# A change to a kernel

A Trainium2 kernel in Tile. Each change is traced through the code before it is run; then its result is given, and at the end why.

## The inputs

From the reference program:

~~~python
D_MODEL = 2048
BATCH = 1
SEQ = 256
DEPTH = 1
GLA_HEADS = 4
GLA_DK = D_MODEL // 2 // GLA_HEADS
GLA_DV = D_MODEL // GLA_HEADS
GLA_QK_W = GLA_HEADS * GLA_DK
GLA_V_W = GLA_HEADS * GLA_DV
GLA_LOWRANK = 16
GLA_GATE_NORM = 16.0
GLA_CHUNK = 64
DIL_PATTERNS = ((128, 1), (512, 4), (2048, 16))
DIL_SLOTS = 8
DIL_HEAD_DIM = 128
DIL_W = DIL_SLOTS * DIL_HEAD_DIM
DIL_STEPS = 128
DIL_BLOCK = 128
N_DIL_HEADS = len(DIL_PATTERNS) * DIL_SLOTS
REL_BUCKETS = 32
REL_MAX_DIST = 2048
D_FF = -(-8 * D_MODEL // (3 * 256)) * 256
RMS_EPS = 1e-6
NEG_INF = -1e30
D_IN = 2 * GLA_QK_W + 2 * GLA_V_W + GLA_LOWRANK + 3 * len(DIL_PATTERNS) * DIL_W + 2 * D_MODEL
kernel_name = "hybrid_gla_dilated_gated_merge"
_first_inputs = setup_inputs
_narrow_inputs = setup_inputs
~~~

The reference program's inputs, by name, type and shape:

~~~text
x: float32 [1, 256, 2048]
attn_norm: float32 [1, 2048]
w_in: float32 [1, 2048, 19472]
w_gk_up: float32 [1, 16, 1024]
b_gk: float32 [1, 1024]
gla_norm: float32 [1, 512]
b_gate: float32 [1, 4096]
w_branch_gla: float32 [1, 2048, 2048]
w_branch_dil: float32 [1, 1024, 2048]
w_out: float32 [1, 2048, 2048]
ffn_norm: float32 [1, 2048]
w_ffn_in: float32 [1, 2048, 11264]
w_ffn_out: float32 [1, 5632, 2048]
rel_bias: float32 [32, 24]
final_norm: float32 [2048]
~~~

## The kernel

This version passes the check below. Parts that the changes do not touch are left out, as marked.

~~~python
import math
from collections import deque
from contextlib import ExitStack
import concourse.bass as bass
import concourse.tile as tile
from concourse import mybir
from concourse.masks import make_identity
from concourse._compat import with_exitstack
F32 = mybir.dt.float32
F32R = mybir.dt.float32r
AF = mybir.ActivationFunctionType
ALU = mybir.AluOpType
AX = mybir.AxisListType
P = 128
D = 2048
S = 256
FF = 5632
KT = D // P
EPS = 1e-6
DILS = (1, 4, 16)
NEG = -1e30
C_Q, C_K, C_V, C_G, C_LR, C_DIL = 0, 1024, 2048, 4096, 6144, 6160
C_GA = C_DIL + 9 * 1024
C_GB = C_GA + D
class HiLo:
    def __init__(self, tiles):
        self.t = [t.rearrange("p (a w q) -> p a w q", a=2, w=2) for t in tiles]
    def hi(self, j):
        return self.t[j // 2][:, j % 2, 0]
    def lo(self, j):
        return self.t[j // 2][:, j % 2, 1]
    def both(self, j):
        return self.t[j // 2][:, j % 2].rearrange("p w q -> p (w q)")
class Job:
    def __init__(self, kind, w, row0, nkt, col0, ncols, ktu, acts, evac, pre=None, pairs=None):
        self.pairs = pairs
        self.kind, self.w, self.row0, self.nkt = kind, w, row0, nkt
        self.col0, self.ncols, self.ktu = col0, ncols, ktu
        self.acts, self.evac, self.pre = acts, evac, pre or {}
@with_exitstack
def trunk_layer(ctx: ExitStack, tc: tile.TileContext, x, attn_norm, w_in, w_gk_up, b_gk, gla_norm,
                b_gate, w_branch_gla, w_branch_dil, w_out, ffn_norm, w_ffn_in, w_ffn_out, rel_bias,
                final_norm, onehot, out):
    nc = tc.nc
    x, w_in, w_gk_up, out = x[0], w_in[0], w_gk_up[0], out[0]
    w_branch_gla, w_branch_dil, w_out = w_branch_gla[0], w_branch_dil[0], w_out[0]
    w_ffn_in, w_ffn_out = w_ffn_in[0], w_ffn_out[0]
    const = ctx.enter_context(tc.tile_pool(name="const", bufs=1))
    ring = ctx.enter_context(tc.tile_pool(name="ring", bufs=1))
    blk = ctx.enter_context(tc.tile_pool(name="blk", bufs=1))
    psum = ctx.enter_context(tc.tile_pool(name="psum", bufs=1, space=bass.MemoryType.PSUM))
    dram = ctx.enter_context(tc.tile_pool(name="dram", bufs=1, space=bass.MemoryType.DRAM))
    ctx.enter_context(tc.manual_schedule())
    def ps_acc():
        return psum.tile([P, 512], F32, name="acc", tag="acc", bufs=4)
    def ps_a():
        return psum.tile([P, 1024], F32, name="psa", tag="psa", bufs=1)
    def ps_b():
        return psum.tile([P, 512], F32, name="psb", tag="psb", bufs=2)
    def ps_pair(i):
        if i < 2:
            return [ps_acc(), ps_acc()]
        if i == 3:
            return [ps_b(), ps_b()]
        t = ps_a()
        return [t[:, 0:512], t[:, 512:1024]]
    def block(tag, i, dt=F32):
        return blk.tile([P, 1024], dt, name=f"{tag}{i}", tag=f"{tag}{i}", bufs=1)
    def hl_block(tag, i):
        return HiLo([block(tag, j, F32R) for j in (i, i + 1)])
    def split_act(hl, src):
        for i in range(2):
            act(hl.t[i][:, :, 0], src[:, 2 * i:2 * i + 2], AF.Copy)
        for i in range(2):
            nc.vector.tensor_sub(hl.t[i][:, :, 1], src[:, 2 * i:2 * i + 2], hl.t[i][:, :, 0].bitcast(F32))
    NRAW, LA = 3, 4
    SETS = {AF.Ln: "natural_log_exp_and_others", AF.Exp: "natural_log_exp_and_others",
            AF.Silu: "silu_and_others", AF.Sigmoid: "sigmoid_and_others"}
    table = [None]
    def need(func):
        if SETS[func] != table[0]:
            table[0] = SETS[func]
            nc.scalar.preload_act_table_set(table[0])
    def act(o, i, func, **kw):
        if func in SETS:
            need(func)
        nc.scalar.activation(o, i, func, **kw)
    need(AF.Ln)
    grow = const.tile([16, P], F32, name="grow")
    nc.scalar.dma_start(grow, attn_norm[0].rearrange("(a p) -> a p", p=P))
    rows = const.tile([20, P], F32, name="rows")
    for r0, v, n in ((0, ffn_norm[0], 16), (16, gla_norm[0], 4)):
        nc.scalar.dma_start(rows[r0:r0 + n], v.rearrange("(a p) -> a p", p=P))
    xb = []
    units, subs, jobs = [], [], []
    def load_x(tag, i0):
        tiles = []
        for c in range(4):
            t = block(tag, i0 + c).rearrange("p (a f) -> p a f", a=2)
            nc.sync.dma_start(t, x[:, c * 512:(c + 1) * 512].rearrange("(a p) f -> p a f", p=P))
            tiles.append(t)
        return tiles
    ident = const.tile([P, P], F32, name="ident")
    make_identity(nc, ident)
    epst = const.tile([P, 1], F32, name="epst")
    nc.vector.memset(epst, EPS)
    def add(job):
        jobs.append(job)
        job.subs = []
        job.units = []
        u1 = 0
        while u1 < job.nkt:
            u0, k = u1, 2 if not jobs[1:] and u1 < 4 else min(job.ktu, job.nkt - u1)
            u1 += k
            unit = dict(job=job, k0=u0, k=k, raw=None)
            units.append(unit)
            ns = 2 if k * job.ncols > 1024 else 1
            step = -(-k // ns)
            for s0 in range(0, k, step):
                sub = dict(job=job, unit=unit, s0=s0, k0=u0 + s0, k=min(step, k - s0), idx=len(job.subs),
                           first=s0 == 0)
                job.subs.append(sub)
                subs.append(sub)
        for i, s in enumerate(job.subs):
            s["last"] = i == len(job.subs) - 1
    def dma(unit):
        job = unit["job"]
        k, n = unit["k"], job.ncols
        unit["raw"] = ring.tile([P, 2048], F32, name="raw", tag="raw", bufs=NRAW)
        r0 = job.row0 + unit["k0"] * P
        nc.sync.dma_start(unit["raw"][:, :k * n].rearrange("p (a n) -> p a n", a=k),
                          job.w[r0:r0 + k * P, job.col0:job.col0 + n].rearrange("(a p) n -> p a n", p=P))
    def split(sub):
        n, k = sub["job"].ncols, sub["k"]
        src = sub["unit"]["raw"][:, sub["s0"] * n:(sub["s0"] + k) * n]
        if sub["job"] is jobs[-1] and sub["idx"] > LA:
            wh, wl = (block("h", 2 * (sub["idx"] - LA) + i, F32R) for i in range(2))
        else:
            wh = ring.tile([P, 1024], F32R, name="wh", tag="wh", bufs=LA + 1)
            wl = ring.tile([P, 1024], F32R, name="wl", tag="wl", bufs=LA + 1)
        act(wh[:, :k * n], src, AF.Copy)
        nc.vector.tensor_sub(wl[:, :k * n], src, wh[:, :k * n].bitcast(F32))
        sub["w"] = [t[:, :k * n].rearrange("p (a n) -> p a n", a=k) for t in (wh, wl)]
    def mains(sub, only=None, part=None):
        job = sub["job"]
        n = job.ncols
        wh, wl = sub["w"]
        if not hasattr(job, "acc"):
            if job.pairs or job.kind == "G":
                job.banks = [b for i in job.pairs or [0] for b in ps_pair(i)]
                if job.kind == "F":
                    job.acc = [job.banks[j // 2][:, (j % 2) * 256:(j % 2) * 256 + 256] for j in range(n // P)]
                else:
                    job.acc = [b[:, :n] if job.kind == "T" else b for b in job.banks]
            elif n <= 256:
                t = ps_acc()
                job.acc = [t[:, 0:256], t[:, 256:512]]
                job.banks = [t]
            elif job.kind == "F":
                job.banks = [ps_acc(), ps_acc()]
                job.acc = [job.banks[j // 2][:, (j % 2) * 256:(j % 2) * 256 + 256] for j in range(n // P)]
            else:
                job.banks = [ps_acc(), ps_acc()]
                job.acc = [b[:, :n] for b in job.banks]
        per_bank = max(1, len(job.acc) // len(job.banks))
        for kk in range(sub["k"]):
            ki = sub["k0"] + kk
            hl, aj = job.acts(ki)
            hi, lo = hl.hi(aj), hl.lo(aj)
            first, last = ki == 0, ki == job.nkt - 1
            if job.kind == "G":
                for j in range(n // P):
                    nc.tensor.matmul(job.acc[j], wh[:, kk, j * P:(j + 1) * P], hl.both(aj), start=first,
                                     stop=last, skip_group_check=True)
                    nc.tensor.matmul(job.acc[j][:, 0:S], wl[:, kk, j * P:(j + 1) * P], hi, start=False,
                                     stop=last, skip_group_check=True)
                continue
            if job.kind == "F":
                groups = [[(wh[:, kk, j * P:(j + 1) * P], hi), (wh[:, kk, j * P:(j + 1) * P], lo),
                           (wl[:, kk, j * P:(j + 1) * P], hi)] for j in range(n // P)]
            else:
                groups = [[(hi[:, a * P:(a + 1) * P], wh[:, kk]), (hi[:, a * P:(a + 1) * P], wl[:, kk]),
                           (lo[:, a * P:(a + 1) * P], wh[:, kk])] for a in range(2)]
            for j, g in enumerate(groups):
                if only not in (None, j):
                    continue
                for i, (st, mv) in enumerate(g):
                    dst = job.acc[j]
                    if part is not None:
                        dst, mv = job.banks[1 + part][:, 0:S], mv[:, part * S:part * S + S]
                    nc.tensor.matmul(dst, st, mv, start=first and i == 0 and j % per_bank == 0,
                                     stop=last and i == 2, skip_group_check=True)
    queue = deque()
    def advance(n=1):
        for _ in range(n):
            if not queue:
                return
            try:
                next(queue[0][1])
                queue[0][2] ^= 1
            except StopIteration:
                queue.popleft()
                return
    def idle(n):
        for _ in range(2 * n + 1):
            yield
    def push(tag, gen):
        queue.append([tag, gen, 0])
    def drain(tag):
        while any(t == tag for t, _, _ in queue):
            advance()
    def col_rstd(name, ss, n):
        p, w = ss.shape
        v = const.tile([p, w], F32, name=f"v_{name}", tag=f"v_{name}")
        r = const.tile([p, w], F32, name=f"r_{name}", tag=f"r_{name}")
        t = const.tile([p, w], F32, name=f"t_{name}", tag=f"t_{name}")
        nc.vector.tensor_scalar(v, ss, 1.0 / n, EPS, op0=ALU.mult, op1=ALU.add)
        act(t, v, AF.Ln)
        act(r, t, AF.Exp, scale=-0.5)
        nc.vector.tensor_mul(t, r, r)
        nc.vector.scalar_tensor_tensor(t, t, -0.5, v, op0=ALU.mult, op1=ALU.mult)
        nc.vector.scalar_tensor_tensor(r, t, 1.5, r, op0=ALU.add, op1=ALU.mult)
        return r
    def row_bcast(name, r):
        pt = ps_b()
        for a in range(2):
            nc.tensor.transpose(pt[:, a * P:(a + 1) * P], r[:, a:a + 1].to_broadcast([P, P]), ident)
        R = const.tile([P, S], F32, name=name)
        nc.scalar.copy(R, pt[:, :S])
        return R
    def scale_split(hl, pt, gcol, js=range(4)):
        for j in js:
            act(hl.hi(j), pt[j], AF.Copy, scale=gcol[:, j:j + 1])
        for j in js:
            nc.vector.scalar_tensor_tensor(hl.lo(j), pt[j], gcol[:, j:j + 1], hl.hi(j).bitcast(F32),
                                           op0=ALU.mult, op1=ALU.subtract)
    def quarters(t):
        return [t[:, j * S:(j + 1) * S] for j in range(4)]
    def to_blocks(tiles, gcol, hl, js, pt):
        for j in js:
            for a in range(2):
                nc.tensor.transpose(pt[j][:, a * P:(a + 1) * P], tiles[:, a, j * P:(j + 1) * P], ident)
        yield
        scale_split(hl, pt, gcol, js)
    hT, x1T = [], []
    def acts_of(blocks):
        return lambda ki: (blocks[ki // 4], ki % 4)
    env = {}
    def fold(job, dst, R=None):
        n = len(job.acc)
        for j in range(n):
            t = const.tile([P, S], F32, name="fold", tag="fold", bufs=2)
            act(t, job.acc[j][:, S:2 * S], AF.Copy)
            nc.vector.tensor_add(dst[:, j], job.acc[j][:, 0:S], t)
        if R:
            nc.vector.tensor_mul(dst, dst, env[R][:, None, :].to_broadcast([P, n, S]))
    def scaled(job, dst, R):
        if job.kind == "G":
            fold(job, dst, R)
            return
        for i, b in enumerate(job.banks):
            nc.vector.tensor_mul(dst[:, 2 * i:2 * i + 2], b.rearrange("p (a t) -> p a t", a=2),
                                 env[R][:, None, :].to_broadcast([P, 2, S]))
    def view(key, slot, a, fresh=True):
        if key not in env:
            env[key] = block("z", slot).rearrange("p (a t) -> p a t", a=a)
        return env[key]
    gctx = ExitStack()
    gtmp = gctx.enter_context(tc.tile_pool(name="gtmp", bufs=1))
    wgk = gtmp.tile([17, 1024], F32, name="wgk")
    nc.gpsimd.dma_start(wgk[0:16], w_gk_up)
    nc.gpsimd.dma_start(wgk[16:17], b_gk)
    lrn = gtmp.tile([P, 2, 16], F32, name="lrn")
    lrT = gtmp.tile([17, S], F32, name="lrT")
    nc.vector.memset(lrT, 1.0)
    inside = gtmp.tile([P, 2 * S], F32, name="inside")
    nc.vector.memset(inside, 1.0)
    nc.vector.memset(inside[:, ::64], 0.0)
    def g_chunk(lo, hi, slots, base):
        def go(job):
            for a in range(2):
                c = lo
                while c < hi:
                    sc = env["rstd"][:, a:a + 1]
                    if c >= 1024:
                        act(lrn[:, a], job.acc[a][:, c - lo:hi - lo], AF.Copy, scale=sc)
                        c = hi
                        continue
                    j = c // 512
                    e = min(hi, (j + 1) * 512)
                    g = view(("g", base + j), slots[j], 2)
                    act(g[:, a, c - j * 512:e - j * 512], job.acc[a][:, c - lo:e - lo],
                                         AF.Silu, scale=sc)
                    c = e
        return go
    def evac_t(key, slot, then=None):
        def go(job):
            v = view(key, slot, 2)
            for a in range(2):
                act(v[:, a], job.acc[a], AF.Copy, scale=env["rstd"][:, a:a + 1])
            if then:
                then()
        return go
    def evac_zf(key, slot):
        def go(job):
            scaled(job, view(key, slot, 4), "R")
        return go
    oglaHL = {}
    def gla_lr():
        yield
        pt = ps_b()
        for a in range(2):
            nc.tensor.transpose(pt[0:16, a * P:(a + 1) * P], lrn[:, a], ident)
        yield
        nc.scalar.copy(lrT[0:16], pt[0:16, :S])
    def gla_head(h, half):
# ... lines 317 to 323 left out
        gk = gtmp.tile([P, 2, S], F32, name="gk", tag="gk")
        ge = gtmp.tile([P, 2, S], F32, name="ge", tag="ge")
        pb = gtmp.tile([P, 2, S], F32, name="pb", tag="pb")
        act(ge, pu, AF.Abs)
        act(ge, ge, AF.Exp, scale=-1.0)
# ... lines 329 to 336 left out
        qe = gtmp.tile([P, 2, S], F32, name="qe", tag="qe")
        ke = gtmp.tile([P, 2, S], F32, name="ke", tag="ke")
        kd = gtmp.tile([P, 2, S], F32, name="kd", tag="kd")
        bl = gtmp.tile([P, 2, 4], F32, name="bl", tag="bl")
        el = gtmp.tile([P, 2, 4], F32, name="el", tag="el")
        sA = gtmp.tile([P, 3, P], F32, name="sA", tag="sA")[:, 0:2]
        mA = gtmp.tile([P, 3, P], F32, name="mA", tag="mA")[:, 0:2]
        nc.vector.tensor_copy(bl, pb[:, :, 63::64])
        act(qe, pb, AF.Exp, scale=1.0 / 16.0)
        act(ke, pb, AF.Exp, scale=-1.0 / 16.0)
# ... lines 347 to 351 left out
        act(kd, kd, AF.Exp, scale=1.0 / 16.0)
# ... lines 353 to 362 left out
        vh = gtmp.tile([P, 2, 512], F32R, name="vh", tag="vh")
        vl = gtmp.tile([P, 2, 512], F32R, name="vl", tag="vl")
# ... lines 365 to 368 left out
        first = True
        for o, st, mv, m in ((0, ke[:, :, 0:128], qe[:, :, 0:128], 128),
                             (128, ke[:, :, 128:256], qe[:, :, 128:256], 128),
                             (256, sA, mA, 128),
                             (384, kd[:, :, 0:64], qe[:, :, 64:128], 64),
                             (448, kd[:, :, 128:192], qe[:, :, 192:256], 64)):
# ... lines 375 to 379 left out
        at = gtmp.tile([P, 3, P], F32, name="at", tag="at")
# ... lines 381 to 384 left out
        ah = gtmp.tile([P, 3, P], F32R, name="ah", tag="sA")
        al = gtmp.tile([P, 3, P], F32R, name="al", tag="mA")
# ... lines 387 to 397 left out
        ss = gtmp.tile([P, 2], F32, name="ss", tag="ss")
        junk = gtmp.tile([P, 512], F32, name="junk", tag="ge")
# ... lines 400 to 410 left out
        hl = hl_block("o", {2: 4, 3: 6, 0: 0, 1: 2}[h])
# ... lines 412 to 415 left out
    ftab = dram.tile([8, 3, 384], F32, name="ftab")
    def bias_table():
        rb = gtmp.tile([33, 24], F32, name="rb")
        oh = [gtmp.tile([33, 512], F32, name="oh", tag=t) for t in ("qe", "ke", "kd")]
        fs = [gtmp.tile([8, 384], F32, name="fs", tag=t) for t in ("gk", "ge", "at")]
# ... lines 421 to 432 left out
    def open_dil():
        drain("bias")
        drain("B")
        gctx.close()
        env["dp"] = dctx.enter_context(tc.tile_pool(name="dtmp", bufs=1))
        load_bias(0)
        for i in range(2):
            odil.append(HiLo([env["dp"].tile([P, 1024], F32R, name=f"od{i}{j}") for j in range(2)]))
    def load_bias(h):
        if h > 7:
            return
        t = env["T", h] = env["dp"].tile([P, 3, 256], F32, name="T", tag="T", bufs=2)
        f = ftab[:, :]
        nc.scalar.dma_start(t, bass.AP(tensor=f.tensor, offset=f.offset + h * 1152,
                                       ap=[[1, P], [384, 3], [1, 256]]))
    def softmax_rows(s, w, n):
        st = env["dp"].tile([P, 4], F32, name="st", tag="st", bufs=2)
        nc.vector.tensor_reduce(st[:, 0:1], s, AX.XY, ALU.max, negate=True)
        act(s, s, AF.Exp, bias=st[:, 0:1], accum_out=st[:, 1:2])
        nc.vector.reciprocal(st[:, 2:3], st[:, 1:2])
        nc.vector.tensor_scalar(s, s, st[:, 2:3], None, op0=ALU.mult)
    def dil_head(h, r):
        dp = env["dp"]
        T = env["T", h]
# ... lines 457 to 463 left out
        p1 = ps_a()
# ... lines 465 to 468 left out
        s1 = dp.tile([P, 3, 256], F32, name="s1", tag="s1")
# ... lines 470 to 478 left out
        s0 = dp.tile([P, 3, P], F32, name="s0", tag="s0")
# ... lines 480 to 488 left out
        e0 = dp.tile([P, 3, S], F32R, name="e0", tag="e0")
        l0 = dp.tile([P, 3, S], F32R, name="l0", tag="s1")
        e1 = dp.tile([P, 3, P], F32, name="e1", tag="e1")
# ... lines 492 to 501 left out
        vh = dp.tile([P, 3, P], F32R, name="vh", tag="s0")
        vl = dp.tile([P, 3, P], F32R, name="vl", tag="vl")
# ... lines 504 to 514 left out
        hl, j = odil[h // 4], h % 4
        act(hl.hi(j), po[:, :S], AF.Copy)
        nc.vector.tensor_sub(hl.lo(j), po[:, :S], hl.hi(j).bitcast(F32))
    def evac_qk(r, g, w, slot):
        def go(job):
            fold(job, view(("qk", r, g), slot, 4)[:, 2 * w:2 * w + 2], "R")
        return go
    h_acts = acts_of(hT)
    def win(kind, col, n, evac, pre=None):
        add(Job(kind, w_in, 0, KT, col, n, 8 if n <= 256 else 4, h_acts, evac, pre))
    def start_half(tag, heads):
        def go():
            for h in heads:
                push(tag, gla_head(h, tag))
        return go
    c0 = C_G + 1024
    for lo, hi in ((0, 348), (348, 694), (694, 1040)):
        ev = g_chunk(lo, hi, (0, 1), 2)
        if hi == 1040:
            def ev(job, f=ev):
                f(job)
                push("A", gla_lr())
# ... lines 537 to 543 left out
    win("F", C_K, 512, evac_zf(("k", "B"), 8))
    win("F", C_Q, 512, evac_zf(("q", "B"), 9), {0: lambda: drain("A")})
    win("T", C_V, 512, evac_t(("v", 0), 0))
    def after_b():
        start_half("B", (0, 1))()
        push("bias", bias_table())
    win("T", C_V + 512, 512, evac_t(("v", 1), 1, after_b))
    def push_heads(r):
        for h in (2 * r, 2 * r + 1):
            push(f"D{r}", dil_head(h, r))
    def first_heads():
        open_dil()
        push_heads(0)
    for r in range(4):
        for g in range(3):
            base = C_DIL + 3072 * g + 256 * r
            first = {0: lambda r=r: drain(f"D{r - 2}")} if g == 0 else None
            slot = ((2, 3, 4), (8, 0, 1))[r % 2][g]
            win("G", base, 256, evac_qk(r, g, 0, slot), first)
            then = evac_qk(r, g, 1, slot)
            if r % 2 and g == 2:
                def then(job, f=then, r=r):
                    f(job)
                    push_heads(r)
            win("G", base + 1024, 256, then)
        if r % 2 == 0:
            for g in range(3):
                then = (first_heads if r == 0 else lambda: push_heads(2)) if g == 2 else None
                first = {0: lambda r=r: drain("D1" if r else "B")} if g == 1 else None
                win("T", C_DIL + 3072 * g + 2048 + 256 * r, 512,
                    evac_t(("vd", r // 2, g), ((5, 6, 7), (9, 5, 6))[r // 2][g], then), first)
    merged = []
    def gate_bias(key, slot, i, half):
        nc.gpsimd.dma_start(view(key, slot, 2), bass.AP(tensor=b_gate.tensor,
                                                        offset=b_gate.offset + half * D + 512 * i,
                                                        ap=[[0, P], [0, 2], [1, 512]]))
    def evac_gate(key):
        def go(job):
            z = env[key]
            for a in range(2):
                nc.vector.scalar_tensor_tensor(z[:, a], job.acc[a], env["rstd"][:, a:a + 1], z[:, a],
                                               op0=ALU.mult, op1=ALU.add)
            act(z, z, AF.Sigmoid)
        return go
    def turn_block(src, hl):
        yield from idle(1)
        pt = ps_a()
        for j in range(4):
            for a in range(2):
                nc.tensor.transpose(pt[:, j * S + a * P:j * S + a * P + P], src[:, a, j * P:(j + 1) * P], ident)
        yield
        split_act(hl, pt.rearrange("p (j t) -> p j t", j=4))
    def evac_branch(key, i, last):
        def go(job):
            z = env[key]
            for a in range(2):
                nc.vector.tensor_mul(z[:, a], job.acc[a], z[:, a])
                if last:
                    nc.vector.tensor_add(z[:, a], z[:, a], env["ga", i][:, a])
            if last:
                hl = hl_block("z", (4, 6, 8, 0)[i])
                merged.append(hl)
                push("M", turn_block(z, hl))
                for k in (("ga", i), ("gb", i)):
                    del env[k]
        return go
    ogla_acts = lambda ki: (oglaHL[ki // 4], ki % 4)
    odil_acts = acts_of(odil)
    turn = [0]
    def fpair():
        turn[0] += 1
        return [(0, 1, 3)[turn[0] % 3]]
    def ga_pre(i):
        def go():
            if i == 0:
                drain("D2")
            for half, key in enumerate(("ga", "gb")):
                gate_bias((key, i), 2 + half, i, half)
        return go
    for i in range(4):
        add(Job("T", w_in, 0, KT, C_GA + 512 * i, 512, 4, h_acts, evac_gate(("ga", i)), {0: ga_pre(i)}))
        add(Job("T", w_in, 0, KT, C_GB + 512 * i, 512, 4, h_acts, evac_gate(("gb", i))))
        add(Job("T", w_branch_gla, 0, 16, 512 * i, 512, 4, ogla_acts, evac_branch(("ga", i), i, False)))
        add(Job("T", w_branch_dil, 0, 8, 512 * i, 512, 4, odil_acts, evac_branch(("gb", i), i, True),
                {0: lambda: drain("D3")}))
    x1 = []
    ss1 = const.tile([P, 2, 4], F32, name="ss1")
    ss2 = const.tile([P, 2, 5], F32, name="ss2")
    def reload_x():
        dctx.close()
        env["fp"] = ctx.enter_context(tc.tile_pool(name="ftmp", bufs=1))
        x1.extend(load_x("o", 4))
        for i in range(2):
            t = block("o", i)
            env["fg", i] = t
            nc.gpsimd.dma_start(t, bass.AP(tensor=final_norm.tensor, offset=final_norm.offset + i * 1024,
                                           ap=[[0, P], [1, 1024]]))
    def ffn_norm_chunk(c):
        yield from idle(1)
        hl = hl_block("h", 2 * c)
        x1T.append(hl)
        yield from to_blocks(x1[c], cols[:, 4 * c:4 * c + 4], hl, range(4),
                             quarters(ps_a()))
        if c == 3:
            tot = const.tile([P, 2], F32, name="tot1")
            nc.vector.tensor_reduce(tot, ss1, AX.X, ALU.add)
            env["rstd2"] = col_rstd("ffn", tot, D)
    def evac_out(c):
        def go(job):
            for a in range(2):
                nc.vector.tensor_add(x1[c][:, a], job.acc[a], x1[c][:, a])
                junk = env["fp"].tile([P, 512], F32, name="junk", tag="junk")
                act(junk, x1[c][:, a], AF.Square, accum_out=ss1[:, a, c:c + 1])
            push("X", ffn_norm_chunk(c))
        return go
    merged_acts = acts_of(merged)
    for c in range(4):
        add(Job("T", w_out, 0, KT, 512 * c, 512, 4, merged_acts, evac_out(c),
                {0: reload_x} if c == 0 else None))
    aT = {}
    def evac_fgate(p):
        def go(job):
            z = env["fp"].tile([P, 2, 512], F32, name="sg", tag="sg", bufs=2)
            env["sg"] = z
            for a in range(2):
                act(z[:, a], job.acc[a], AF.Silu, scale=env["rstd2"][:, a:a + 1])
        return go
    def evac_fup(p):
        def go(job):
            z = env["sg"]
            for a in range(2):
                nc.vector.scalar_tensor_tensor(z[:, a], job.acc[a], env["rstd2"][:, a:a + 1], z[:, a],
                                               op0=ALU.mult, op1=ALU.mult)
            aT[p] = hl_block("z", (2 * p + 2) % 10)
            push("A", turn_block(z, aT[p]))
        return go
    def evac_down(c, last):
        def go(job):
            for a in range(2):
                nc.vector.tensor_add(x1[c][:, a], job.acc[a], x1[c][:, a])
                if last:
                    junk = env["fp"].tile([P, 512], F32, name="junk", tag="junk")
                    act(junk, x1[c][:, a], AF.Square, accum_out=ss2[:, a, c:c + 1])
                    fg = env["fg", c // 2][:, (c % 2) * 512:(c % 2) * 512 + 512]
                    nc.gpsimd.tensor_mul(x1[c][:, a], x1[c][:, a], fg)
        return go
    x1_acts = acts_of(x1T)
    def pair(p):
        for col, ev in ((512 * p, evac_fgate(p)), (FF + 512 * p, evac_fup(p))):
            first = (p, col) == (0, 0)
            add(Job("T", w_ffn_in, 0, KT, col, 512, 4, x1_acts, ev,
                    {5: lambda: drain("X")} if first else None, pairs=fpair()))
    def down(p0, n, last):
        acts = lambda ki, p0=p0: (aT[p0 + ki // 4], ki % 4)
        for c in range(4):
            pre = {2 * (n - 1): lambda: drain("A")} if c == 0 else None
            add(Job("T", w_ffn_out, p0 * 512, 4 * n, 512 * c, 512, 4, acts, evac_down(c, last), pre, pairs=fpair()))
    for p in range(11):
        pair(p)
        if p == 4:
            down(0, 4, False)
        if p == 8:
            down(4, 4, False)
    down(8, 3, True)
    def rows_to_cols(r, n, name):
        pt = ps_b()
        nc.tensor.transpose(pt[:, 0:n], r, ident[0:n, 0:n])
        c = const.tile([P, n], F32, name=name)
        nc.vector.tensor_copy(c, pt[:, 0:n])
        return c
    state = dict(unit=0, split=0)
    def next_dma():
        if state["unit"] < len(units):
            dma(units[state["unit"]])
            state["unit"] += 1
    def next_split():
        i = state["split"]
        if i < len(subs):
            split(subs[i])
            state["split"] += 1
            if i + 1 == len(subs) or subs[i + 1]["unit"] is not subs[i]["unit"]:
                next_dma()
    def load_half(i):
        if i % 2 == 0:
            xb.append(block("o", i // 2).rearrange("p (a f) -> p a f", a=2))
        nc.sync.dma_start(xb[i // 2][:, :, (i % 2) * 256:(i % 2) * 256 + 256],
                          x[:, i * 256:(i + 1) * 256].rearrange("(a p) f -> p a f", p=P))
    for i in range(6):
        load_half(i)
        if i in (0, 1, 3):
            next_dma()
    gcols = rows_to_cols(grow, 16, "gcols")
    ss0 = const.tile([P, 2, 4], F32, name="ss0")
    def prologue(i):
        c = i // 2
        if i % 2 == 0:
            hT.append(hl_block("h", 2 * c))
        js = [2 * (i % 2), 2 * (i % 2) + 1]
        t = ps_a() if i % 3 == 2 else ps_b()
        pt = {j: t[:, (j % 2) * S:(j % 2) * S + S] for j in js}
        for _ in to_blocks(xb[c], gcols[:, 4 * c:4 * c + 4], hT[c], js, pt):
            pass
    def squares(c):
        junk = gtmp.tile([P, 2, 512], F32, name="junk", tag="vh")
        act(junk[:, 0], xb[c][:, 0], AF.Square, accum_out=ss0[:, 0, c:c + 1])
        nc.vector.scalar_tensor_tensor(junk[:, 1], xb[c][:, 1], 1.0, xb[c][:, 1], op0=ALU.mult, op1=ALU.mult,
                                       accum_out=ss0[:, 1, c:c + 1])
    def input_rstd():
        tot = const.tile([P, 2], F32, name="tot0")
        nc.vector.tensor_reduce(tot, ss0, AX.X, ALU.add)
        env["rstd"] = col_rstd("attn", tot, D)
        need(AF.Silu)
        yield from idle(1)
        env["R"] = row_bcast("R", env["rstd"])
    done = 0
    for i in range(8):
# ... lines 760 to 766 left out
        if i == 1 or i > 2:
            mains(subs[done])
            done += 1
    while state["split"] < done + LA:
        next_split()
    cols = rows_to_cols(rows, 20, "cols")
    pending = None
    for i in range(done, len(subs) - len(jobs[-1].subs)):
        sub = subs[i]
        next_split()
        if i == 9:
            push("S", input_rstd())
        if pending and (pending is not jobs[0] or i >= 12):
            pending.evac(pending)
            pending = None
        hook = sub["job"].pre.get(sub["idx"])
        if hook:
            hook()
        advance()
        mains(sub)
        advance()
        if sub["last"]:
            pending = sub["job"]
    tot = const.tile([P, 2], F32, name="tot2")
    def add_tokens(src, a, q):
        w = slice(q * S, q * S + S)
        nc.vector.tensor_add(x1[3][:, a, w], src, x1[3][:, a, w])
        junk = env["fp"].tile([P, 512], F32, name="junk", tag="junk")
        act(junk[:, 0:S], x1[3][:, a, w], AF.Square, accum_out=ss2[:, a, 3 + q:4 + q])
    def finish_tokens(a):
        nc.vector.tensor_reduce(tot[:, a:a + 1], ss2[:, a], AX.X, ALU.add)
        r = col_rstd(f"fin{a}", tot[:, a:a + 1], D)
        for c in range(3):
            if c == 1:
                nc.scalar.mul(x1[c][:, a], x1[c][:, a], r)
            else:
                nc.vector.tensor_scalar(x1[c][:, a], x1[c][:, a], r, None, op0=ALU.mult)
            nc.sync.dma_start(out[a * P:(a + 1) * P, c * 512:(c + 1) * 512], x1[c][:, a])
        nc.vector.scalar_tensor_tensor(x1[3][:, a], x1[3][:, a], r, env["fg", 1][:, 512:1024],
                                       op0=ALU.mult, op1=ALU.mult)
        nc.sync.dma_start(out[a * P:(a + 1) * P, 1536:2048], x1[3][:, a])
    job = jobs[-1]
    job.pairs = [job.pairs[0], 2]
    need(AF.Ln)
    for i, sub in enumerate(job.subs):
        next_split()
        if pending:
            pending.evac(pending)
            pending = None
        mains(sub, 0)
    for q in range(2):
        for i, sub in enumerate(job.subs):
            mains(sub, 1, q)
        if q == 0:
            for k in range(2):
# ... lines 822 to 825 left out
_INS = ["x", "attn_norm", "w_in", "w_gk_up", "b_gk", "gla_norm", "b_gate", "w_branch_gla", "w_branch_dil",
        "w_out", "ffn_norm", "w_ffn_in", "w_ffn_out", "rel_bias", "final_norm"]
def _onehot():
    import numpy as np
    hot = np.zeros((33, 3, 384), np.float32)
    for g, d in enumerate(DILS):
        for i in range(384):
            delta = i - 127
            b = 32
            if 0 <= delta <= 128 * d and delta % d == 0:
                dist = np.maximum(delta, 1).astype(np.float64)
                b = delta if delta < 16 else min(
                    31, 16 + int((np.log(dist / 16) / math.log(2048 / 16) * 16).astype(np.int64)))
            hot[b, g, i] = 1.0
    return hot
def kernel(**inputs):
    import numpy as _np
    import concourse.bacc as _bacc
    import concourse.tile as _tile
    from concourse import mybir as _mybir
    from concourse.bass_utils import run_bass_kernel_spmd as _run
    nc = _bacc.Bacc("TRN2", target_bir_lowering=False, num_devices=1)
    arrays, args = {}, []
    host = {name: _np.ascontiguousarray(inputs[name]) for name in _INS}
    host["onehot"] = _onehot()
    for name, a in host.items():
        arrays[f"in_{name}_dram"] = a
        args.append(nc.dram_tensor(f"in_{name}_dram", a.shape, _mybir.dt.from_np(a.dtype), kind="ExternalInput").ap())
    args.append(nc.dram_tensor("out_0_dram", (1, S, D), _mybir.dt.float32, kind="ExternalOutput").ap())
# ... lines 855 to 859 left out
~~~

## The check

Each version is built for the chip and then run in the instruction-level simulator with its race detector on. The run must end, and the outputs must be finite and agree with the reference within bounds. A version can fail by a data race, a semaphore race, a deadlock, NaN or inf, wrong values, a read of memory that it has not written, or a refusal by the build. The simulator fills memory that was never written with NaN and refuses most reads of bytes that still belong to an earlier tile. Tile gives a tile its slot at its first write; tiles of one tag take their slots in the order in which the code first writes them, while other ready work may be reordered; a deadlock over slots is found when the kernel is built. The race detector takes semaphore waits and drains, with what follows from them, as order. Queue order serves between TensorE's matmuls and transposes, except in the row-tile case below; on another engine it does not order a compute instruction's write after an earlier compute instruction's read, whatever the distance. It also counts as data races, when nothing orders them, two engines on one PSUM bank and 32-partition quadrant, reads included; two matmuls from different row tiles of one tiling mode into one bank and quadrant; and two Pool instructions in which different Q7 cores both read or both write the same 16 partitions, the cores being counted from each operand's start partition. A wait on an engine's compute instruction covers its earlier compute instructions. Most reads of SBUF or PSUM bytes last written under another tensor's name are refused, padding included.

## Change 1, to the kernel above

~~~diff
--- before.py
+++ after.py
@@ -32,8 +32,10 @@
     def both(self, j):
         return self.t[j // 2][:, j % 2].rearrange("p w q -> p (w q)")
 class Job:
-    def __init__(self, kind, w, row0, nkt, col0, ncols, ktu, acts, evac, pre=None, pairs=None):
+    def __init__(self, kind, w, row0, nkt, col0, ncols, ktu, acts, evac, pre=None, pairs=None,
+                 col1=None, fast=(), forms=None):
         self.pairs = pairs
+        self.col1, self.fast, self.forms = col1, fast, forms
         self.kind, self.w, self.row0, self.nkt = kind, w, row0, nkt
         self.col0, self.ncols, self.ktu = col0, ncols, ktu
         self.acts, self.evac, self.pre = acts, evac, pre or {}
@@ -104,10 +106,75 @@
     make_identity(nc, ident)
     epst = const.tile([P, 1], F32, name="epst")
     nc.vector.memset(epst, EPS)
+    def add_steps(job):
+        seen = {}
+        for st in range(job.nkt // 2):
+            unit = dict(job=job, k0=2 * st, k=2, raw=None)
+            units.append(unit)
+            if st in job.fast:
+                plan = (("b11", ((0, "a11", "p1"),)), ("b2", ((0, "a12", "p2"), (1, "s4", "p3"))),
+                        ("t13", ((0, "s1", "p5"), (1, "s3", "p7"))), ("t24", ((0, "s2", "p6"), (1, "a22", "p4"))))
+            else:
+                plan = tuple((f"b{a + 1}", ((0, f"a1{a + 1}", "p2"), (1, f"a1{a + 1}", "p3"),
+                                            (0, f"a2{a + 1}", "p4"), (1, f"a2{a + 1}", "p8"))) for a in range(2))
+            for src, prods in plan:
+                sub = dict(job=job, unit=unit, step=st, src=src, idx=len(job.subs), prods=[])
+                for f, a, b in prods:
+                    pr = dict(f=f, a=a, b=b, first=b not in seen, last=False)
+                    seen[b] = pr
+                    sub["prods"].append(pr)
+                job.subs.append(sub)
+                subs.append(sub)
+        for pr in seen.values():
+            pr["last"] = True
+        for i, s in enumerate(job.subs):
+            s["last"] = i == len(job.subs) - 1
+    def raw_step(unit):
+        return unit["raw"].rearrange("p (a c n) -> p a c n", a=2, c=2)
+    def sums(sub):
+        if sub.get("src") not in ("t13", "t24"):
+            return
+        b = raw_step(sub["unit"])
+        if sub["src"] == "t13":
+            t = sub["unit"]["t"] = env["fp"].tile([P, 4, 512], F32, name="t", tag="t")
+            nc.vector.tensor_sub(t[:, 0:2], b[:, :, 1], b[:, 0])
+        else:
+            t = sub["unit"]["t"]
+            nc.vector.tensor_sub(t[:, 2], b[:, 1, 1], t[:, 0])
+            nc.vector.tensor_sub(t[:, 3], b[:, 1, 0], t[:, 2])
+    def step_src(sub):
+        b = raw_step(sub["unit"])
+        src = sub["src"]
+        if src == "b11":
+            return b[:, 0, 0:1]
+        if src[0] == "b":
+            return b[:, int(src[1]) - 1]
+        return sub["unit"]["t"][:, 0:2] if src == "t13" else sub["unit"]["t"][:, 2:4]
+    def step_acts(job, st, a):
+        if a[0] == "s":
+            f = job.forms(st)
+            return [f[:, w, int(a[1]) - 1] for w in range(2)]
+        hl, j = job.acts(2 * st + int(a[2]) - 1)
+        q = slice(0, P) if a[1] == "1" else slice(P, 2 * P)
+        return hl.hi(j)[:, q], hl.lo(j)[:, q]
+    def step_mains(sub):
+        job = sub["job"]
+        if not hasattr(job, "bank"):
+            acc = [ps_acc() for _ in range(4)] + ps_pair(2) + ps_pair(3)
+            job.bank = dict(zip(("p1", "p2", "p3", "p5", "p7", "p6", "p4", "p8"), acc))
+        for pr in sub["prods"]:
+            wh, wl = (t[:, pr["f"]] for t in sub["w"])
+            hi, lo = step_acts(job, sub["step"], pr["a"])
+            for i, (st, mv) in enumerate(((hi, wh), (hi, wl), (lo, wh))):
+                nc.tensor.matmul(job.bank[pr["b"]], st, mv, start=pr["first"] and i == 0,
+                                 stop=pr["last"] and i == 2, skip_group_check=True)
     def add(job):
         jobs.append(job)
         job.subs = []
         job.units = []
+        if job.kind == "S":
+            add_steps(job)
+            return
         u1 = 0
         while u1 < job.nkt:
             u0, k = u1, 2 if not jobs[1:] and u1 < 4 else min(job.ktu, job.nkt - u1)
@@ -128,9 +195,25 @@
         k, n = unit["k"], job.ncols
         unit["raw"] = ring.tile([P, 2048], F32, name="raw", tag="raw", bufs=NRAW)
         r0 = job.row0 + unit["k0"] * P
+        if job.kind == "S":
+            for a in range(2):
+                w = job.w[r0 + a * P:r0 + a * P + P]
+                nc.sync.dma_start(raw_step(unit)[:, a],
+                                  bass.AP(tensor=w.tensor, offset=w.offset + job.col0,
+                                          ap=[list(w.ap[0]), [job.col1 - job.col0, 2], [1, n]]))
+            return
         nc.sync.dma_start(unit["raw"][:, :k * n].rearrange("p (a n) -> p a n", a=k),
                           job.w[r0:r0 + k * P, job.col0:job.col0 + n].rearrange("(a p) n -> p a n", p=P))
     def split(sub):
+        if sub["job"].kind == "S":
+            src = step_src(sub)
+            n = src.shape[1]
+            wh, wl = (ring.tile([P, 1024], F32R, name=m, tag=m, bufs=LA + 1) for m in ("wh", "wl"))
+            wh, wl = (t[:, :n * 512].rearrange("p (a n) -> p a n", a=n) for t in (wh, wl))
+            act(wh, src, AF.Copy)
+            nc.vector.tensor_sub(wl, src, wh.bitcast(F32))
+            sub["w"] = [wh, wl]
+            return
         n, k = sub["job"].ncols, sub["k"]
         src = sub["unit"]["raw"][:, sub["s0"] * n:(sub["s0"] + k) * n]
         if sub["job"] is jobs[-1] and sub["idx"] > LA:
@@ -143,6 +226,9 @@
         sub["w"] = [t[:, :k * n].rearrange("p (a n) -> p a n", a=k) for t in (wh, wl)]
     def mains(sub, only=None, part=None):
         job = sub["job"]
+        if job.kind == "S":
+            step_mains(sub)
+            return
         n = job.ncols
         wh, wl = sub["w"]
         if not hasattr(job, "acc"):
@@ -633,11 +719,31 @@
         dctx.close()
         env["fp"] = ctx.enter_context(tc.tile_pool(name="ftmp", bufs=1))
         x1.extend(load_x("o", 4))
+    def load_fg():
         for i in range(2):
-            t = block("o", i)
+            t = block("h", 6 + i)
             env["fg", i] = t
             nc.gpsimd.dma_start(t, bass.AP(tensor=final_norm.tensor, offset=final_norm.offset + i * 1024,
                                            ap=[[0, P], [1, 1024]]))
+    FAST = (0, 1, 2, 4, 5, 6)
+    x1F = {}
+    def x1_forms():
+        yield from idle(1)
+        for n, st in enumerate(FAST):
+            t = x1T[st // 2].t[st % 2]
+            a = env["fp"].tile([P, 2, S], F32, name="fa", tag="u0")
+            f = env["fp"].tile([P, 4, P], F32, name="ff", tag="u1")
+            nc.vector.tensor_add(a, t[:, :, 0].bitcast(F32), t[:, :, 1].bitcast(F32))
+            nc.vector.tensor_add(f[:, 0], a[:, 0, P:], a[:, 1, P:])
+            nc.vector.tensor_sub(f[:, 2], a[:, 0, 0:P], a[:, 0, P:])
+            nc.vector.tensor_sub(f[:, 1], f[:, 0], a[:, 0, 0:P])
+            nc.vector.tensor_sub(f[:, 3], a[:, 1, 0:P], f[:, 1])
+            b = x1F[st] = block(*(("o", n) if n < 4 else ("z", 4 + n)), F32R).rearrange(
+                "p (w f q) -> p w f q", w=2, f=4)
+            act(b[:, 0], f, AF.Copy)
+            nc.vector.tensor_sub(b[:, 1], f, b[:, 0].bitcast(F32))
+            yield
+            yield
     def ffn_norm_chunk(c):
         yield from idle(1)
         hl = hl_block("h", 2 * c)
@@ -648,11 +754,12 @@
             tot = const.tile([P, 2], F32, name="tot1")
             nc.vector.tensor_reduce(tot, ss1, AX.X, ALU.add)
             env["rstd2"] = col_rstd("ffn", tot, D)
+            push("F", x1_forms())
     def evac_out(c):
         def go(job):
             for a in range(2):
                 nc.vector.tensor_add(x1[c][:, a], job.acc[a], x1[c][:, a])
-                junk = env["fp"].tile([P, 512], F32, name="junk", tag="junk")
+                junk = env["fp"].tile([P, 512], F32, name="junk", tag="u3")
                 act(junk, x1[c][:, a], AF.Square, accum_out=ss1[:, a, c:c + 1])
             push("X", ffn_norm_chunk(c))
         return go
@@ -668,42 +775,84 @@
             for a in range(2):
                 act(z[:, a], job.acc[a], AF.Silu, scale=env["rstd2"][:, a:a + 1])
         return go
-    def evac_fup(p):
+    held = []
+    def turn_up(p, z, hold):
+        aT[p] = hl_block("z", 2 * p % 8)
+        held.append(turn_block(z, aT[p]))
+        if not hold:
+            while held:
+                push("A" if len(held) > 1 else "A2", held.pop(0))
+    def evac_fup(p, hold):
         def go(job):
             z = env["sg"]
             for a in range(2):
                 nc.vector.scalar_tensor_tensor(z[:, a], job.acc[a], env["rstd2"][:, a:a + 1], z[:, a],
                                                op0=ALU.mult, op1=ALU.mult)
-            aT[p] = hl_block("z", (2 * p + 2) % 10)
-            push("A", turn_block(z, aT[p]))
+            turn_up(p, z, hold)
+        return go
+    def evac_step1(job):
+        u = job.u = [env["fp"].tile([P, 512], F32, name=f"u{i}", tag=f"u{i}") for i in range(4)]
+        b = job.bank
+        act(u[0], b["p1"], AF.Copy)
+        nc.vector.tensor_add(u[1], u[0], b["p6"])
+        nc.vector.tensor_add(u[2], u[1], b["p7"])
+        nc.vector.tensor_add(u[1], u[1], b["p5"])
+        nc.vector.tensor_add(u[3], u[2], b["p5"])
+    def evac_step2(p):
+        def go(job):
+            u, b = job.u, job.bank
+            z = env["fp"].tile([P, 2, 512], F32, name="sg", tag="sg", bufs=2)
+            nc.vector.tensor_add(z[:, 0], u[0], b["p2"])
+            act(z[:, 0], z[:, 0], AF.Silu, scale=env["rstd2"][:, 0:1])
+            nc.vector.tensor_add(u[1], u[1], b["p3"])
+            nc.vector.tensor_add(z[:, 1], u[2], b["p4"])
+            act(z[:, 1], z[:, 1], AF.Silu, scale=env["rstd2"][:, 1:2])
+            nc.vector.tensor_add(u[3], u[3], b["p8"])
+            for a in range(2):
+                nc.vector.scalar_tensor_tensor(z[:, a], u[1 + 2 * a], env["rstd2"][:, a:a + 1], z[:, a],
+                                               op0=ALU.mult, op1=ALU.mult)
+            turn_up(p, z, False)
         return go
     def evac_down(c, last):
         def go(job):
             for a in range(2):
                 nc.vector.tensor_add(x1[c][:, a], job.acc[a], x1[c][:, a])
                 if last:
-                    junk = env["fp"].tile([P, 512], F32, name="junk", tag="junk")
+                    junk = env["fp"].tile([P, 512], F32, name="junk", tag="u3")
                     act(junk, x1[c][:, a], AF.Square, accum_out=ss2[:, a, c:c + 1])
                     fg = env["fg", c // 2][:, (c % 2) * 512:(c % 2) * 512 + 512]
                     nc.gpsimd.tensor_mul(x1[c][:, a], x1[c][:, a], fg)
         return go
     x1_acts = acts_of(x1T)
-    def pair(p):
-        for col, ev in ((512 * p, evac_fgate(p)), (FF + 512 * p, evac_fup(p))):
+    def pair(p, hold):
+        for col, ev in ((512 * p, evac_fgate(p)), (FF + 512 * p, evac_fup(p, hold))):
             first = (p, col) == (0, 0)
             add(Job("T", w_ffn_in, 0, KT, col, 512, 4, x1_acts, ev,
-                    {5: lambda: drain("X")} if first else None, pairs=fpair()))
+                    {5: lambda: drain("X")} if first else None, pairs=[3] if col >= FF else [0]))
+    def fast_pair(p):
+        def start():
+            drain("F")
+            drain("A")
+            drain("A2")
+        job = Job("S", w_ffn_in, 0, KT, 512 * p, 512, 2, x1_acts, evac_step2(p), {0: start}, None,
+                  FF + 512 * p, FAST, lambda st: x1F[st])
+        add(job)
+        job.pre[len(job.subs) - 2] = lambda: evac_step1(job)
     def down(p0, n, last):
         acts = lambda ki, p0=p0: (aT[p0 + ki // 4], ki % 4)
         for c in range(4):
-            pre = {2 * (n - 1): lambda: drain("A")} if c == 0 else None
+            pre = {2 * (n - 2): lambda: drain("A"), 2 * (n - 1): lambda: drain("A2")} if c == 0 else None
+            if c == 0 and last:
+                pre[0] = load_fg
             add(Job("T", w_ffn_out, p0 * 512, 4 * n, 512 * c, 512, 4, acts, evac_down(c, last), pre, pairs=fpair()))
+    fastp = (1, 3, 4, 6, 8, 10)
     for p in range(11):
-        pair(p)
-        if p == 4:
-            down(0, 4, False)
-        if p == 8:
-            down(4, 4, False)
+        if p in fastp:
+            fast_pair(p)
+        else:
+            pair(p, p + 1 in fastp)
+        if p in (3, 7):
+            down(p - 3, 4, False)
     down(8, 3, True)
     def rows_to_cols(r, n, name):
         pt = ps_b()
@@ -719,6 +868,8 @@
     def next_split():
         i = state["split"]
         if i < len(subs):
+            if i + 1 < len(subs):
+                sums(subs[i + 1])
             split(subs[i])
             state["split"] += 1
             if i + 1 == len(subs) or subs[i + 1]["unit"] is not subs[i]["unit"]:
@@ -791,7 +942,7 @@
     def add_tokens(src, a, q):
         w = slice(q * S, q * S + S)
         nc.vector.tensor_add(x1[3][:, a, w], src, x1[3][:, a, w])
-        junk = env["fp"].tile([P, 512], F32, name="junk", tag="junk")
+        junk = env["fp"].tile([P, 512], F32, name="junk", tag="u3")
         act(junk[:, 0:S], x1[3][:, a, w], AF.Square, accum_out=ss2[:, a, 3 + q:4 + q])
     def finish_tokens(a):
         nc.vector.tensor_reduce(tot[:, a:a + 1], ss2[:, a], AX.X, ALU.add)
~~~

### Trace

1. Hunks in order.
- `Job` gains `col1`, `fast`, `forms`.
- New helpers `add_steps`, `raw_step`, `sums`, `step_src`, `step_acts`, `step_mains`: kind "S" runs a seven-product scheme over 8 PSUM banks, with a tile `t` in `env["fp"]`.
- `dma` and `split` get an S branch on `raw`, `wh`, `wl`.
- `load_fg` moves final_norm from o0/o1 to h6/h7.
- `x1_forms` writes o0..o3, z8, z9, with temporaries on u0/u1. The junk tiles move to tag u3.
- `turn_up` and `held` delay the transposes of some pairs. `aT[p]` moves to `hl_block("z", 2 * p % 8)`.
- `evac_step1`/`evac_step2` combine the products on u0..u3.
- `pair`, `fast_pair` and `down` get a new schedule: fastp = (1, 3, 4, 6, 8, 10), downs after p = 3, p = 7 and the end.
- `next_split` calls `sums(subs[i + 1])`.

2. Is the algebra right? `b` is (k tile, column half).
- `b[:, :, 1]` = (B12, B22) and `b[:, 0]` = (B11, B12), so t0 = B12-B11 = T1 and t1 = B22-B12 = T3. Then t2 = B22-T1 = T2 and t3 = B21-T2 = -T4.
- Forms: f0 = A21+A22 = S1, f1 = S1-A11 = S2, f2 = A11-A21 = S3, f3 = A12-S2 = S4, indexed by `int(a[1]) - 1`.
- C11 = p1+p2. C12 = p1+p6+p5+p3. C21 = p1+p6+p7+p4, since p4 carries -T4. C22 = p1+p6+p7+p5+p8.
- Slow steps 3 and 7 add A1k·Bk into p2/p3 and A2k·Bk into p4/p8.

`evac_step1` leaves u1 = p1+p6+p5, u2 = p1+p6+p7, u3 = u2+p5, which agrees. Values are sound.

3. Do start and stop flags cover each bank? `first=b not in seen` gives step 0 for p1..p7 and step 3 for p8. Each product has its own 512-column fp32 bank, so one start clears only its own bits, as the Trainium skill's PSUM page says of the zero region. There are 6·4+2·2 = 28 subs. The hook at idx 26 reads p1, p5, p6, p7, whose last products are in step 6, idx 20..23 plus 3 slow subs; idx 26 and 27 belong to step 7 and touch only p2, p3, p4, p8. No shared bank.

4. Are eight banks free at an S start? `ps_acc()` four times, `ps_pair(2)` two halves of psa, `ps_pair(3)` two psb: 4+2+2 = 8. A queued `turn_block` taking `ps_a` between would wait on the S job's own bank. `start` drains F, A, A2. The preceding ordinary pair's evac runs before the hook, and with hold set it queues nothing: p = 0, 2, 5, 9 stand directly before 1, 3, 6, 10. Before 4 and 8 stands a down, whose evac pushes nothing. Thus nothing queued lands inside an S job.

5. Who writes `t` and the raw bytes before `sums`? While `b2` is split, `sums` of t13 runs on the same unit, already loaded. While t13 is split, t24's sums write `t[:, 2:4]`. The next unit's `t` comes after the previous t24 split was issued. `env["fp"]` exists, since `reload_x` runs at the first w_out job. Each DVE operand is SBUF or a single PSUM input, legal.

6. Space: the fp pool is t 8 KiB, sg 8 KiB, u0..u3 8 KiB, 24 KiB in all. The printed dtmp tiles closed before it already hold od 16, T 6, s1 3, s0 1.5, e0 3, e1 1.5, vl 1.5 KiB. Fits in what was released.

7. Block reuse. o0..o3 held `oglaHL` blocks, last read by the branch products. z8/z9 held merged[2], last read in w_out, before `x1_forms` is pushed at chunk 3's end. aT stays in z0..z7. h6/h7 hold x1T[3] until job 10; `load_fg` runs at the first sub of the last down. The last job's extra split block (idx 5) is h2/h3. These close.

8. Does every down find its aT written? The writer is `split_act(hl, ...)` in `turn_block`, which runs only once pushed:
`held.append(turn_block(z, aT[p]))`, `if not hold: while held: push(...)`.
- p = 0: `1 in fastp`, held. p = 1 fast: pushes 0 as A, 1 as A2. p = 2 held; p = 3 pushes 2 as A, 3 as A2. `down(0, 4)` drains A at idx 4 and A2 at idx 6. Subs hold 2 k tiles, so idx 4 is ki 8 (aT[2]) and idx 6 is ki 12 (aT[3]). Covered.
- p = 4 fast: held = [4], pushed as A2. p = 5: `6 in fastp`, held. p = 6: pushes 5 as A, 6 as A2, which the advances during pair 7 work off.
- p = 7: the call is `pair(p, p + 1 in fastp)`, and 8 is in (1, 3, 4, 6, 8, 10). So hold is True and held = [turn_block 7] with nothing pushed.

9. What comes next in the job list after pair 7? `if p in (3, 7): down(p - 3, 4, False)` adds down(4, 4), ahead of fast pair 8. Its `acts` is `aT[p0 + ki // 4]`: for ki = 12..15 that is aT[7]. The key exists, because `turn_up` calls `hl_block("z", 6)` in the evac, so there is no KeyError. At idx 6, `drain("A2")` looks only at the queue; turn_block 7 sits in `held`, so the drain returns at once. `mains` then issues matmuls with `hi`, `lo` of aT[7], whose two tiles on z6 and z7 have had no write. All four column jobs do the same. The first flush is `turn_up(8, z, False)` in `evac_step2` of pair 8, after the whole down(4, 4). No printed line writes those tiles earlier.

10. What form does it take? The z6/z7 bytes last carried aT[3] under another tile's name. A tile gets its slot at its first write, and here the read is issued first, under `manual_schedule`. The read therefore meets a tile that holds nothing of its own: memory unwritten, or still the earlier tile's. Wrong values would need the read to be allowed. A build stall over the slot is conceivable, since the later write comes behind the read and the slot behind the write, but the direct description is a read before any write.

11. The rest: p = 9 is held and flushed by p = 10, and `down(8, 3)` drains A at idx 2 (aT[9]) and A2 at idx 4 (aT[10]). aT[8] was pushed by pair 8, along with the late 7. Fine.

12. Weighing: steps 2 to 7 close, while step 9 is certain on every schedule because it is the order in which the code issues the instructions. Forecast: the version fails at down(4, 4), reading aT[7] before its transposed data is written; a deadlock or refusal at build over that unslotted tile is the less likely form.

Verdict before the run: it reads memory that it has not written, or goes out of bounds (chance of passing: 4 in 100).

### Result

The version read memory that it had not written, or went out of bounds.

~~~text
RuntimeError: Attempt to read data for sbuf tensor z6_12561 (id: 1909) accessed memory that's potentially conflicting with
  - z6_10648 (line 70, id: 1589)
~~~

## Trying a fix

Steps 8 to 10 found it. z6_12561 is aT[7]'s first tile; z6_10648, 320 ids earlier (1909 against 1589), is aT[3]'s. A repair must queue turn_block 7 before down(4, 4), so only `pair(p, p + 1 in fastp)` changes; other holds directly precede their fast pair.

~~~diff
--- before.py
+++ after.py
@@ -851,5 +851,5 @@
             fast_pair(p)
         else:
-            pair(p, p + 1 in fastp)
+            pair(p, p + 1 in fastp and p != 7)
         if p in (3, 7):
             down(p - 3, 4, False)
~~~

Pair 7's evac runs before down(4, 4)'s first matmul and now queues turn_block 7 as A2. The drain at idx 6 therefore writes z6 and z7 before ki 12. Its transposes need psa, while down(4, 4)'s jobs hold only acc or psb banks, and fast pair 8 drains the queue first. The remaining risk is a fault hidden in pairs 8 to 10 or the tail with load_fg, or a bound on the values; a pass is likely. Chance of passing: 86 in 100.

The patched version passed the check.

The run confirms that queueing turn block 7 before `drain("A2")` cures the fault, and that pairs 8 to 10 and the tail pass; the patched version was not run on a chip. The cause's "must queue turn_block 7 before down(4, 4)" is too strict: flushing `held` ahead of the drain at idx 6 would also serve. Nor does "The drain at idx 6 therefore writes z6 and z7" hold: `turn_block` ends at its fifth `advance`, two come with each sub, and nothing stands ahead of it in the queue, so it is worked off at idx 2 and the drain finds it already done. The patch gives up only the hold on pair 7; no other printed hold needs mending.

## Why change 1 failed

The deciding rule is the check's: most reads of bytes still owned by an earlier tile are refused, as the one here was. Before the change `evac_fup` pushed each `turn_block` at once, so the calls of `advance`, or at the latest `drain("A")`, ran it before its readers. `held` took that away for p = 7. A chip would be harmed (not run): by the code's order the matmuls would take old data for `aT[7]`.

The trace in hindsight. Steps 8 and 9 decided it, and both hold.

Step 3 is false in "whose last products are in step 6, idx 20..23 plus 3 slow subs". Steps 0 to 2 fill idx 0 to 11, slow step 3 fills 12 and 13, steps 4 to 6 fill 14 to 25, so step 6 is idx 22 to 25, with 2 slow subs before it. Its conclusion for the hook at idx 26 holds.

The first result settles step 10's doubt: a refused read was reported, not a build stall over the slot. The patched version's pass bears out that the order was the whole fault.

To carry over. When a change defers the generator that writes a tile into a holding list, check for each deferred index, in job order, that the list is flushed to the queue, and the generator run from it, before the first instruction that reads the tile; a drain of the queue does not cover the list.
